# A change to a kernel

A Trainium2 kernel in Tile for eight cores. Each change is traced through the code before it is run; then its result is given, and at the end why.

## The inputs

From the reference program:

~~~python
D_MODEL = 2048
BATCH = 1
SEQ = 256
DEPTH = 1
NSA_HEADS = 8
NSA_GROUPS = 2
NSA_HPG = NSA_HEADS // NSA_GROUPS
NSA_HD = 128
CMP_LEN = 32
CMP_STRIDE = 16
CMP_HID = 256
SLC_LEN = 64
SLC_TOPK = 16
WINDOW = 512
Q_BLOCK = 128
ML_HEADS = 4
ML_DQK = 128
ML_DV = 256
ML_CHUNK = 64
ML_CONV = 4
D_FF = 5632
FFN_CONV = 3
ALPHA = (2 * DEPTH) ** 0.25
BETA = (8 * DEPTH) ** -0.25
LN_EPS = 1e-5
NEG_INF = -1e30
IN_SIZES = (NSA_HEADS * NSA_HD, 3 * 2 * NSA_GROUPS * NSA_HD, 3 * NSA_HEADS,
            2 * ML_HEADS * ML_DQK, ML_HEADS * ML_DV, 2 * ML_HEADS, ML_HEADS * ML_DV, 2 * D_MODEL)
IN_COLS = (NSA_HEADS * NSA_HD + 3 * 2 * NSA_GROUPS * NSA_HD + 3 * NSA_HEADS
           + 2 * ML_HEADS * ML_DQK + ML_HEADS * ML_DV + 2 * ML_HEADS + ML_HEADS * ML_DV + 2 * D_MODEL)
kernel_name = "nsa_mlstm_convffn_hybrid"
_drawn_inputs = setup_float32
def setup_float32(seed: int = 0) -> dict:
    key = jax.random.key(0)
    ks = jax.random.split(key, 24)
    def nrm(k, shape, scale):
        return jax.random.normal(k, shape, jnp.float32) * scale
    d = D_MODEL
    ml_qk_w = 2 * ML_HEADS * ML_DQK
    f_bias = jnp.linspace(3.0, 6.0, ML_HEADS)[None, :] + nrm(ks[9], (DEPTH, ML_HEADS), 0.1)
    i_bias = nrm(ks[10], (DEPTH, ML_HEADS), 0.1)
    return {
        "x": nrm(ks[0], (BATCH, SEQ, d), 1.0),
        "c": nrm(ks[1], (BATCH, d), 1.0),
        "w_ada": nrm(ks[2], (DEPTH, d, 6 * d), d ** -0.5),
        "b_ada": nrm(ks[3], (DEPTH, 6 * d), 0.01),
        "w_in": nrm(ks[4], (DEPTH, d, IN_COLS), d ** -0.5),
        "cmp_pe": nrm(ks[5], (DEPTH, 2, CMP_LEN, NSA_HD), 0.02),
        "cmp_w1": nrm(ks[6], (DEPTH, 2, CMP_LEN * NSA_HD, CMP_HID), (CMP_LEN * NSA_HD) ** -0.5),
        "cmp_w2": nrm(ks[7], (DEPTH, 2, CMP_HID, NSA_HD), CMP_HID ** -0.5),
        "ml_conv_w": nrm(ks[8], (DEPTH, ML_CONV, ml_qk_w), ML_CONV ** -0.5),
        "ml_conv_b": nrm(ks[11], (DEPTH, ml_qk_w), 0.01),
        "ml_gate_b": jnp.concatenate([i_bias, f_bias], axis=-1),
        "ml_norm_g": 1.0 + nrm(ks[12], (DEPTH, ML_HEADS * ML_DV), 0.02),
        "w_br_nsa": nrm(ks[13], (DEPTH, NSA_HEADS * NSA_HD, d), (NSA_HEADS * NSA_HD) ** -0.5),
        "w_br_ml": nrm(ks[14], (DEPTH, ML_HEADS * ML_DV, d), (ML_HEADS * ML_DV) ** -0.5),
        "w_o": nrm(ks[15], (DEPTH, d, d), BETA * d ** -0.5),
        "w_up": nrm(ks[16], (DEPTH, d, 2 * D_FF), d ** -0.5),
        "ffn_conv_w": nrm(ks[17], (DEPTH, FFN_CONV, D_FF), FFN_CONV ** -0.5),
        "ffn_conv_b": nrm(ks[18], (DEPTH, D_FF), 0.01),
        "w_down": nrm(ks[19], (DEPTH, D_FF, d), BETA * D_FF ** -0.5),
        "ln_g": 1.0 + nrm(ks[20], (DEPTH, 2, d), 0.02),
        "ln_b": nrm(ks[21], (DEPTH, 2, d), 0.01),
    }
def setup_float32(seed=0):
    import zlib
    import numpy as np
    out = dict(_drawn_inputs(seed))
    spreads = {}
    factors = {'b_ada': 6.782,
     'cmp_pe': 198.59,
     'ml_conv_b': 23.334,
     'ml_norm_g': 92.963,
     'ffn_conv_b': 22.893,
     'ln_b': 3.865}
    for name, (base, spread) in spreads.items():
        noise = np.random.default_rng([zlib.crc32(name.encode()), seed]).standard_normal(out[name].shape)
        drawn = base * np.exp(spread * noise) if base else spread * noise
        out[name] = __import__('jax').numpy.asarray(drawn.astype(out[name].dtype))
    for name, factor in factors.items():
        out[name] = (out[name] * factor).astype(out[name].dtype)
    return out
def setup_inputs():
    return {k: jnp.asarray(v).astype(jnp.bfloat16) for k, v in setup_float32(0).items()}
~~~

## The kernel

This version passes the check below.

~~~python
import numpy as np
from concourse import mybir, bass
F32 = mybir.dt.float32
BF = mybir.dt.bfloat16
ACT = mybir.ActivationFunctionType
OP = mybir.AluOpType
AX = mybir.AxisListType
EIGHT = ("core_a", "core_b", "hbm")
ALPHA = float(2 ** 0.25)
SCALE = float(128 ** -0.5)
EPS = 1e-5
NEG = -1e30
GROUPS = [list(range(8))]
def input_shard_spec():
    return {
        "cmp_w1": (None, "core_a", ("core_b", "hbm"), None),
        "cmp_pe": (None, "core_a", ("core_b", "hbm"), None),
        "ml_conv_w": (None, None, ("core_b", "hbm")),
        "ml_conv_b": (None, ("core_b", "hbm")),
        "w_br_nsa": (None, None, EIGHT),
        "w_br_ml": (None, None, EIGHT),
        "w_o": (None, EIGHT, None),
        "ffn_conv_w": (None, None, EIGHT),
        "ffn_conv_b": (None, EIGHT),
        "w_down": (None, EIGHT, None),
    }
def _core_table():
    out = np.zeros((8, 128, 804), np.float32)
    part = np.arange(128)
    tok_in = part % 32
    keys = np.arange(256)
    blocks = np.arange(15)
    for r in range(8):
        tok = 32 * r + tok_in
        out[r, :, 0:256] = np.where(keys[None] <= tok[:, None], 0.0, NEG)
        valid = (16 * blocks + 31)[None] <= tok[:, None]
        out[r, :, 256:271] = np.where(valid, 0.0, NEG)
        out[r, :, 272:287] = valid
        out[r, :, 288:544] = keys[None] == tok[:, None]
        for half in range(2):
            src = half * 128 + part
            out[r, :, 544 + 128 * half:672 + 128 * half] = src[:, None] == tok[None]
        flag = 1.0 if r >= 4 else 0.0
        out[r, :, 800] = flag
        out[r, :, 801] = 1.0 - flag
        out[r, :, 802] = 1.0 - 2.0 * flag
    return out.reshape(8 * 128, 804)
def _static_f32():
    out = np.zeros((128, 388), np.float32)
    p = np.arange(128)
    out[:, 0:128] = (p[:, None] % 16 == p[None] % 16) / 8.0
    out[:, 128:256] = np.eye(128)
    out[:, 256:260] = p[:, None] // 32 == np.arange(4)[None]
    out[0:4, 260:388] = np.arange(4)[:, None] == p[None] // 32
    return out
def _static_bf16():
    out = np.zeros((128, 1392), np.float32)
    p = np.arange(128)
    out[:, 0:128] = np.eye(128)
    wide = np.zeros((128, 240), np.float32)
    wide[p, 112 + p % 16] = 0.5
    out[:, 128:368] = wide
    row = np.arange(64)
    for m in range(8):
        out[0:64, 368 + 128 * m:496 + 128 * m] = row[:, None] == 8 * (p[None] // 16) + m
    return out
def kernel(tc, ins, outs):
    import contextlib
    import ml_dtypes
    nc = tc.nc
    out = outs[0]
    tbl_core = nc.inline_tensor(_core_table().astype(ml_dtypes.bfloat16), name="tblcore")
    tbl_f32 = nc.inline_tensor(_static_f32(), name="tblfull")
    tbl_bf = nc.inline_tensor(_static_bf16().astype(ml_dtypes.bfloat16), name="tblhalf")
    with contextlib.ExitStack() as stack:
        P = stack.enter_context(tc.sbuf_pool(name="main", bufs=1))
        BIG = stack.enter_context(tc.sbuf_pool(name="big", bufs=1))
        PS = stack.enter_context(tc.psum_pool(name="ps", bufs=8))
        def sb(shape, dt, name, **kw):
            return P.tile(shape, dt, name=name, **kw)
        def ps(shape, name, dt=F32):
            return PS.tile(shape, dt, name=name, tag="bank")
        pid = nc.sync.partition_id()
        spid = nc.scalar.partition_id()
        gpid = nc.gpsimd.partition_id()
        vpid = nc.vector.partition_id()
        mod1_all = sb([128, 8, 4], F32, "mod1_all")
        a_all = sb([128, 8, 2, 256], BF, "a_all")
        b_all = sb([128, 8, 2, 256], BF, "b_all")
        c_all = sb([128, 8, 2, 32], BF, "c_all")
        h_all = sb([128, 8, 60], F32, "h_all")
        yn_all = sb([128, 8, 8, 32], BF, "yn_all")
        ym_all = sb([128, 8, 8, 32], BF, "ym_all")
        mod2_all = sb([64, 128], BF, "mod2_all")
        a_flat = a_all[:].rearrange("p r g t -> p (r g t)")
        b_flat = b_all[:].rearrange("p r g t -> p (r g t)")
        r1_all = [a_flat[:, 2048 * t:2048 * t + 2048] for t in range(2)]
        r2_all = r1_all
        h2_all = b_flat.rearrange("p (t r k q) -> p t r k q", t=2, r=8, k=16)
        fin_all = [b_flat[:, 2048 * t:2048 * t + 2048].rearrange("p (r f) -> p r f", r=8) for t in range(2)]
        shared = [mod1_all, a_all, b_all, c_all, h_all, yn_all, ym_all, mod2_all]
        cc = stack.enter_context(tc.collective(
            replica_groups=GROUPS, shared_outs=[t[:] for t in shared], sems=24))
        sems = iter(cc.sems)
        def share(dst, src, **pattern):
            sem = next(sems)
            inc = cc.remote_dma_broadcast_einops(dst, src, remote_sem=sem, **pattern)
            trig = cc.last_trigger
            cc.wait_inc(sem, inc, acquire=[dst])
            return trig
        def dep(a, b):
            tc.add_manual_dep(a.ins, b.ins.name, mybir.DependencyInfo(mybir.DependencyClass.Sync, mybir.DependencyReason.DATA),
                              reason="hold bulk loads behind an exchange")
        bulk = []
        def ld(dst, src, after=None, **kw):
            ins_ = nc.sync.dma_start(out=dst, in_=src, **kw)
            if after is not None:
                dep(ins_, after)
            elif len(bulk) >= 3:
                dep(ins_, bulk[-3])
            bulk.append(ins_)
        mhalf = sb([128, 1], F32, "mhalf")
        nc.gpsimd.memset(mhalf[:], -0.5)
        cw = ins["ffn_conv_w"][0]
        cb = ins["ffn_conv_b"][0]
        c_sb = sb([16, 128], BF, "c_sb")
        nc.scalar.dma_start(out=c_sb[:], in_=ins["c"][0].rearrange("(k p) -> k p", p=128))
        ca = sb([20, 128], BF, "ca")
        for j in range(2):
            nc.scalar.dma_start(out=ca[16 + 2 * j:18 + 2 * j, :],
                                in_=ins["b_ada"][0].rearrange("(s c) -> s c", s=6)[j, bass.ds(spid * 256, 256)].rearrange("(h p) -> h p", p=128))
        cst = sb([128, 1392], BF, "cst")
        nc.scalar.dma_start(out=cst[:, 0:368], in_=tbl_bf[:, 0:368])
        flag_bf = sb([128, 4], BF, "flag_bf")
        nc.scalar.dma_start(out=flag_bf[:], in_=tbl_core[bass.ds(spid * 128, 128), 800:804])
        ident = cst[:, 0:128]
        pick = cst[:, 128:368]
        rows = sb([26, 128], BF, "rows")
        rowl = sb([32, 128], BF, "rowl")
        nc.gpsimd.memset(rowl[:], 0.0)
        cw = ins["ffn_conv_w"][0]
        cb = ins["ffn_conv_b"][0]
        nc.scalar.dma_start(out=rows[0:8, :], in_=ins["ml_conv_w"][0].rearrange("j (b p) -> (j b) p", p=128))
        nc.scalar.dma_start(out=rows[8:10, :], in_=ins["ml_conv_b"][0].rearrange("(b p) -> b p", p=128))
        nc.gpsimd.dma_start(out=rows[10:18, :], in_=ins["cmp_pe"][0, 0])
        nc.gpsimd.dma_start(out=rows[18:26, :], in_=ins["ml_norm_g"][0].rearrange("(k p) -> k p", p=128))
        xh = [P.tile([128, 2048], BF, name=f"xh{t}", tag=f"xh{t}") for t in range(2)]
        x_sb = [P.tile([128, 2048], BF, name=f"x_sb{t}", tag=f"part{t}") for t in range(2)]
        xr = ins["x"][0].rearrange("(t p) d -> p t d", p=128)
        for t in range(2):
            ld(x_sb[t][:], xr[:, t, :])
        ada = ins["w_ada"][0].rearrange("(k p) (s c) -> p k s c", p=128, s=6)
        ada1 = [BIG.tile([128, 16, 256], BF, name=f"ada1_{s}", offset=s * 8192) for s in range(2)]
        for s in range(2):
            for h in range(2):
                ld(ada1[s][:, 8 * h:8 * h + 8, :], ada[:, 8 * h:8 * h + 8, s, bass.ds(pid * 256, 256)])
        w_in = ins["w_in"][0].rearrange("(k p) c -> p k c", p=128)
        def unit(off, name, offset, after=None):
            w = BIG.tile([128, 16, 256], BF, name=name, offset=offset)
            for h in range(2):
                ld(w[:, 8 * h:8 * h + 8, :], w_in[:, 8 * h:8 * h + 8, bass.ds(off, 256)], after if h == 0 else None)
            return w
        ge = lambda n: (pid + (8 - n)) // 8
        wA = unit(pid * 256 + 1024 + ge(3) * 256 + ge(4) * 280, "wA", 16384)
        gb = sb([4, 2], BF, "gb")
        nc.gpsimd.dma_start(out=gb[:], in_=ins["ml_gate_b"][0].rearrange("(s h) -> h s", s=2), allow_slow_non_contiguous=True)
        ct = sb([16, 128], F32, "ct")
        nc.scalar.activation(ct[:], c_sb[:], ACT.Tanh, scale=0.5)
        ch = sb([16, 128], F32, "ch")
        nc.vector.tensor_scalar(ch[:], c_sb[:], 0.5, None, OP.mult)
        nc.vector.scalar_tensor_tensor(ca[0:16, :], ct[:], 1.0, ch[:], OP.add, OP.mult)
        pc_ = ps([128, 20], "pc_", BF)
        nc.tensor.transpose(pc_[:], ca[:], ident[0:20, 0:20])
        cT = sb([128, 16], BF, "cT")
        nc.vector.tensor_copy(cT[:], pc_[:, 0:16])
        bada1 = sb([128, 2, 2], F32, "bada1")
        nc.vector.tensor_copy(bada1[:].rearrange("p s h -> p (s h)"), pc_[:, 16:20])
        for t in range(2):
            st = sb([128, 4, 6], F32, f"xst{t}")
            for j in range(4):
                nc.vector.bn_stats(st[:, j, :], x_sb[t][:, 512 * j:512 * j + 512])
            mv = sb([128, 2], F32, f"xmv{t}")
            nc.vector.bn_aggr(mv[:], st[:].rearrange("p a b -> p (a b)"))
            rs = sb([128, 1], F32, f"xrs{t}")
            nc.vector.tensor_scalar(rs[:], mv[:, 1:2], EPS, None, OP.add)
            nc.gpsimd.tensor_tensor(rs[:], rs[:], mhalf[:], OP.pow)
            nc.vector.tensor_scalar(xh[t][:], x_sb[t][:], mv[:, 0:1], rs[:], OP.subtract, OP.mult)
        pcol = ps([128, 26], "pcol", BF)
        nc.tensor.transpose(pcol[:], rows[:], ident[0:26, 0:26])
        cols = sb([128, 26], F32, "cols")
        nc.vector.tensor_copy(cols[:], pcol[:])
        taps = cols[:, 0:8].rearrange("p (j b) -> p b j", b=2)
        tapb = cols[:, 8:10]
        peT = cols[:, 10:18]
        ng = cols[:, 18:26]
        flags = sb([128, 4], F32, "flags")
        nc.vector.tensor_copy(flags[:], flag_bf[:])
        tapf = sb([128, 2, 4], F32, "tapf")
        nc.vector.tensor_scalar(tapf[:], taps, flags[:, 0:1], None, OP.mult)
        nc.vector.tensor_scalar(tapf[:, :, 3:4], tapf[:, :, 3:4], flags[:, 1:2], None, OP.add)
        tapbh = sb([128, 2], F32, "tapbh")
        nc.vector.tensor_scalar(tapbh[:], tapb, flags[:, 0:1], 0.5, OP.mult, OP.mult)
        diag = sb([128, 2, 4, 128], BF, "diag")
        for b in range(2):
            for j in range(4):
                nc.gpsimd.tensor_scalar(diag[:, b, j, :], ident, tapf[:, b, j:j + 1], None, OP.mult)
        xT = []
        for g in range(4):
            pt = ps([128, 4, 256], f"xT{g}", BF)
            xT.append(pt)
        pm = ps([128, 4], "pm")
        for t in range(2):
            for g in range(4):
                for i in range(4):
                    k = 4 * g + i
                    nc.tensor.transpose(xT[g][:, i, 128 * t:128 * t + 128], xh[t][:, 128 * k:128 * k + 128], ident)
            for h in range(2):
                for k in range(16):
                    nc.tensor.matmul(pm[:, 2 * t + h:2 * t + h + 1], ada1[t][:, k, 128 * h:128 * h + 128], cT[:, k:k + 1],
                                     start=(k == 0), stop=(k == 15))
        mod1 = sb([128, 4], F32, "mod1")
        nc.vector.tensor_tensor(mod1[:, 0:2], pm[:, 0:2], bada1[:, 0, :], OP.add)
        t_mod1 = nc.vector.scalar_tensor_tensor(mod1[:, 2:4], pm[:, 2:4], 1.0, bada1[:, 1, :], OP.add, OP.add)
        share(mod1_all[:], mod1[:], repeat="R p f -> S p R f")
        core = sb([128, 804], BF, "core")
        stat = sb([128, 388], F32, "stat")
        wB = unit(pid * 256 + 1792 + ge(1) * 256 + ge(3) * 792, "wB", 24576, t_mod1)
        wC = unit(pid * 256 + ge(4) * 3616, "wC", 32768)
        ld(core[:], tbl_core[bass.ds(pid * 128, 128), :])
        ld(stat[:], tbl_f32[:])
        ld(cst[:, 368:1392], tbl_bf[:, 368:1392])
        cw1 = P.tile([128, 8, 256], BF, name="cw1", tag="cw1")
        ld(cw1[:], ins["cmp_w1"][0, 0].rearrange("(p h) c -> h p c", h=128))
        cw2 = sb([128, 2, 2, 128], BF, "cw2")
        ld(cw2[:], ins["cmp_w2"][0].rearrange("v (h p) d -> p v h d", p=128))
        hT = P.tile([128, 16, 256], BF, name="hT", tag="hT")
        order = [0, 4, 5, 1, 6, 2, 7, 3, 12, 8, 13, 9, 14, 10, 15, 11]
        for k in order:
            sc = mod1_all[:, k // 2, 2 + k % 2:3 + k % 2]
            sh = mod1_all[:, k // 2, k % 2:k % 2 + 1]
            if (k // 4) % 2 == 0:
                nc.scalar.activation(hT[:, k, :], xT[k // 4][:, k % 4, :], ACT.Identity, bias=sh, scale=sc)
            else:
                nc.vector.tensor_scalar(hT[:, k, :], xT[k // 4][:, k % 4, :], sc, sh, OP.mult, OP.add)
        def project_t(dst, w):
            for b in range(2):
                for n, k in enumerate(order):
                    nc.tensor.matmul(dst[:, b, :], w[:, k, 128 * b:128 * b + 128], hT[:, k, :], start=(n == 0), stop=(n == 15))
        ub = sb([128, 2, 259], BF, "ub")
        nc.gpsimd.memset(ub[:, :, 0:3], 0.0)
        for b in range(2):
            psA = ps([128, 256], "psA")
            for n, k in enumerate(order):
                nc.tensor.matmul(psA[:], wA[:, k, 128 * b:128 * b + 128], hT[:, k, :], start=(n == 0), stop=(n == 15))
            nc.scalar.copy(ub[:, b, 3:259], psA[:])
        psB = ps([128, 2, 256], "psB")
        def project_b(t):
            for k in range(16):
                nc.tensor.matmul(psB[:, t, :], hT[:, k, 128 * t:128 * t + 128], wB[:, k, :], start=(k == 0), stop=(k == 15))
        project_b(0)
        at = P.tile([128, 2, 256], F32, name="at", tag="sm0")
        ah = P.tile([128, 2, 256], F32, name="ah", tag="sm1")
        a_snd = P.tile([128, 2, 256], BF, name="a_snd", tag="mg")
        for b in range(2):
            psF = ps([128, 256], "psF")
            for j in range(4):
                nc.tensor.matmul(psF[:], diag[:, b, j, :], ub[:, b, j:j + 256], start=(j == 0), stop=(j == 3))
            nc.scalar.activation(at[:, b, :], psF[:], ACT.Tanh, bias=tapbh[:, b:b + 1], scale=0.5)
            nc.vector.tensor_scalar(ah[:, b, :], psF[:], 0.5, tapbh[:, b:b + 1], OP.mult, OP.add)
            nc.vector.tensor_scalar(at[:, b, :], at[:, b, :], flags[:, 2:3], 1.0, OP.max, OP.add)
            t_a = nc.vector.tensor_tensor(a_snd[:, b, :], at[:, b, :], ah[:, b, :], OP.mult)
        share(a_all[:], a_snd[:], repeat="R p b t -> S p R b t")
        wD = [unit(pid * 256 + 5664 + 2048 * i, f"wD{i}", 40960 + 8192 * i, t_a if i == 0 else None) for i in range(2)]
        project_b(1)
        b_snd = P.tile([128, 2, 256], BF, name="b_snd", tag="h2")
        for t in range(2):
            nc.vector.tensor_copy(b_snd[:, t, :], psB[:, t, :])
        share(b_all[:], b_snd[:], repeat="R p t c -> S p R t c")
        psC = ps([128, 2, 256], "psC")
        project_t(psC, wC)
        c_snd = sb([128, 8, 2, 32], BF, "c_snd")
        nc.scalar.copy(c_snd[:].rearrange("p s b t -> p b s t"), psC[:].rearrange("p b (s t) -> p b s t", s=8))
        share(c_all[:].rearrange("p r b t -> p r (b t)"), c_snd[:].rearrange("p s b t -> p s (b t)"), rearrange="R p S f -> S p R f")
        wbn = BIG.tile([128, 8, 256], BF, name="wbn", offset=0)
        ld(wbn[:], ins["w_br_nsa"][0].rearrange("(k p) c -> p k c", p=128))
        wbm = BIG.tile([128, 8, 256], BF, name="wbm", offset=4096)
        ld(wbm[:], ins["w_br_ml"][0].rearrange("(k p) c -> p k c", p=128))
        wo = BIG.tile([128, 2, 2048], BF, name="wo", offset=8192)
        for h in range(2):
            ld(wo[:, h, :], ins["w_o"][0].rearrange("(k p) c -> p k c", p=128)[:, h, :])
        ada2 = []
        for s in range(4):
            w = BIG.tile([128, 16, 256], BF, name=f"ada2_{s}", offset=(61440, 69632, 16384, 24576)[s])
            for h in range(2):
                ld(w[:, 8 * h:8 * h + 8, :], ada[:, 8 * h:8 * h + 8, 2 + s, bass.ds(pid * 256, 256)])
            ada2.append(w)
        xo = sb([128, 2, 256], BF, "xo")
        for t in range(2):
            ld(xo[:, t, :], ins["x"][0, bass.ds(pid * 16 + 128 * t, 16), :].rearrange("p (c f) -> c p f", c=8))
        lnv = sb([128, 4, 256], BF, "lnv")
        for i in range(2):
            for j, nm in enumerate(("ln_g", "ln_b")):
                ld(lnv[:, 2 * j + i, :], ins[nm][0, i].rearrange("(c f) -> c f", c=8).unsqueeze(1).to_broadcast([8, 16, 256]))
        small = []
        for j in range(4):
            small.append(nc.gpsimd.dma_start(out=rowl[24 + 2 * j:26 + 2 * j, :],
                                in_=ins["b_ada"][0].rearrange("(s c) -> s c", s=6)[2 + j, bass.ds(gpid * 256, 256)].rearrange("(h p) -> h p", p=128)))
        for j in range(3):
            small.append(nc.gpsimd.dma_start(out=rowl[6 * j:6 * j + 5, :], in_=cw[j, 0:640].rearrange("(k p) -> k p", p=128)))
            small.append(nc.gpsimd.dma_start(out=rowl[6 * j + 5:6 * j + 6, 0:64], in_=cw[j, 640:704].unsqueeze(0)))
        small.append(nc.gpsimd.dma_start(out=rowl[18:23, :], in_=cb[0:640].rearrange("(k p) -> k p", p=128)))
        small.append(nc.gpsimd.dma_start(out=rowl[23:24, 0:64], in_=cb[640:704].unsqueeze(0)))
        for ins_ in small:
            dep(ins_, t_a)
        blk = sb([128, 8, 2, 15], BF, "blk")
        a5 = a_all[:].rearrange("p r g (n s q) -> p r g n s q", s=2, q=8)
        kv = vpid // 4
        jh = (vpid % 4) // 2
        jl = vpid % 2
        src5 = a5[:, bass.ds(kv, 1), :, bass.ds(jh, 15), bass.ds(jl, 1), :]
        for g in range(2):
            nc.vector.tensor_tensor(blk[:, :, g, :].rearrange("p q n -> p n q"),
                                    src5[:, :, g, :, :, :].rearrange("p o n s q -> p (o n s) q"),
                                    peT.unsqueeze(1).to_broadcast([128, 15, 8]), OP.add)
        psH = ps([128, 2, 30], "psH")
        for hh in range(2):
            for q in range(8):
                nc.tensor.matmul(psH[:, hh, :], cw1[:, q, 128 * hh:128 * hh + 128], blk[:, q, :, :].rearrange("p g n -> p (g n)"),
                                 start=(q == 0), stop=(q == 7))
        h_snd = sb([128, 60], F32, "h_snd")
        nc.vector.tensor_copy(h_snd[:], psH[:].rearrange("p a b -> p (a b)"))
        share(h_all[:], h_snd[:], repeat="R p f -> S p R f")
        gif = sb([128, 2, 8], F32, "gif")
        nc.vector.tensor_copy(gif[:], b_all[:, 7, :, 0:8])
        identf = stat[:, 128:256]
        psI = ps([4, 2, 256], "psI")
        for s in range(2):
            for t in range(2):
                nc.tensor.transpose(psI[:, s, 128 * t:128 * t + 128], gif[:, t, 4 * s:4 * s + 4], identf)
        psGs = ps([128, 24], "psGs")
        for t in range(2):
            nc.tensor.matmul(psGs[:], core[:, 544 + 128 * t:672 + 128 * t], b_all[:, 2, t, 0:24], start=(t == 0), stop=(t == 1))
        tg = sb([128, 2, 4, 3], F32, "tg")
        nc.scalar.activation(tg[:].rearrange("p g h b -> p (g h b)"), psGs[:], ACT.Tanh, scale=0.5)
        tgm = sb([128, 6, 4], F32, "tgm")
        for g in range(2):
            nc.vector.tensor_tensor(tgm[:, 3 * g:3 * g + 3, :], tg[:, g, :, :].rearrange("p h b -> p b h"),
                                    stat[:, 256:260].unsqueeze(1).to_broadcast([128, 3, 4]), OP.mult)
        gat = sb([128, 6], F32, "gat")
        nc.vector.tensor_reduce(gat[:], tgm[:], AX.X, OP.add)
        gt = [sb([128, 2, 256], BF, f"gt{i}") for i in range(2)]
        def merge_gate(i, b):
            pD = ps([128, 256], f"psD{i}{b}")
            for n, k in enumerate(order):
                nc.tensor.matmul(pD[:], wD[i][:, k, 128 * b:128 * b + 128], hT[:, k, :], start=(n == 0), stop=(n == 15))
            nc.scalar.activation(gt[i][:, b, :], pD[:], ACT.Tanh, scale=0.5)
        mask = core[:, 0:256]
        qo = sb([128, 2, 2, 32], BF, "qo")
        nc.vector.tensor_copy(qo[:], a_all[:, 4:6, :, bass.ds(vpid * 32, 32)])
        psM = ps([128, 256], "psM")
        for m in range(4):
            nc.tensor.matmul(psM[32 * m:32 * m + 32, :], qo[:, m // 2, m % 2, :], a_all[:, 6 + m // 2, m % 2, :], start=True, stop=True)
        gbf = sb([4, 2], F32, "gbf")
        nc.vector.tensor_copy(gbf[:], gb[:])
        fr = sb([4, 256], F32, "fr")
        nc.vector.tensor_scalar(fr[:], psI[:, 1, :], gbf[:, 1:2], None, OP.add)
        fa = sb([4, 256], F32, "fa")
        nc.vector.scalar_tensor_tensor(fa[:], fr[:], -1.0, fr[:], OP.mult, OP.max)
        fe = sb([4, 256], F32, "fe")
        nc.scalar.activation(fe[:], fa[:], ACT.Exp, scale=-1.0)
        fl = sb([4, 256], F32, "fl")
        nc.scalar.activation(fl[:], fe[:], ACT.Ln, bias=1.0)
        merge_gate(0, 0)
        h1 = sb([128, 2, 60], F32, "h1")
        nc.vector.tensor_reduce(h1[:], h_all[:].rearrange("p (v j) f -> p v f j", v=2), AX.X, OP.add)
        hx = sb([128, 2, 60], F32, "hx")
        nc.vector.tensor_tensor(hx[:], h1[:], h1[:], OP.mult)
        nc.vector.tensor_scalar(hx[:], hx[:], 0.044715, 1.0, OP.mult, OP.add)
        nc.vector.tensor_tensor(hx[:], hx[:], h1[:], OP.mult)
        nc.scalar.activation(hx[:], hx[:], ACT.Tanh, scale=float(np.sqrt(2.0 / np.pi)))
        nc.vector.tensor_scalar(h1[:], h1[:], 0.5, None, OP.mult)
        gel = sb([128, 2, 2, 2, 15], BF, "gel")
        nc.vector.scalar_tensor_tensor(gel[:].rearrange("p v h g n -> p v (h g n)"), hx[:], 1.0, h1[:], OP.add, OP.mult)
        psK = ps([128, 30], "psK")
        for hh in range(2):
            nc.tensor.matmul(psK[:], cw2[:, 0, hh, :], gel[:, 0, hh].rearrange("p g n -> p (g n)"), start=(hh == 0), stop=(hh == 1))
        kcT = sb([128, 2, 15], BF, "kcT")
        nc.vector.tensor_copy(kcT[:].rearrange("p g n -> p (g n)"), psK[:])
        psV = ps([15, 2, 128], "psV")
        for g in range(2):
            for hh in range(2):
                nc.tensor.matmul(psV[:, g, :], gel[:, 1, hh, g, :], cw2[:, 1, hh, :], start=(hh == 0), stop=(hh == 1))
        vc = sb([15, 2, 128], BF, "vc")
        nc.vector.tensor_copy(vc[:], psV[:])
        lf = sb([4, 256], F32, "lf")
        nc.vector.scalar_tensor_tensor(lf[:], fr[:], 0.0, fl[:], OP.min, OP.subtract)
        one4 = sb([4, 256], F32, "one4")
        nc.gpsimd.memset(one4[:], 1.0)
        rb = sb([4, 2, 256], F32, "rb")
        nc.vector.tensor_tensor_scan(rb[:, 1, :], one4[:], lf[:], 0.0, OP.mult, OP.add)
        nc.vector.scalar_tensor_tensor(rb[:, 0, :], psI[:, 0, :], gbf[:, 0:1], rb[:, 1, :], OP.add, OP.subtract)
        ynT = sb([128, 8, 32], BF, "ynT")
        soft = []
        for g in range(2):
            qg = c_all[:, 2 * g:2 * g + 2, :, :].rearrange("p r b t -> p (r b t)")
            psS = ps([128, 2, 256], f"psS{g}")
            for br in range(2):
                nc.tensor.matmul(psS[:, br, :], qg, a_all[:, 2 + br, g, :], start=True, stop=True)
            psSc = ps([128, 15], f"psSc{g}")
            nc.tensor.matmul(psSc[:], qg, kcT[:, g, :], start=True, stop=True)
            soft.append((psS, psSc))
        def softmax(g):
            psS, psSc = soft[g]
            sm = P.tile([128, 2, 256], F32, name=f"sm{g}", tag=f"sm{g}")
            smc = sb([128, 15], F32, f"smc{g}")
            mx = sb([128, 3], F32, f"mx{g}")
            for br in range(2):
                nc.vector.tensor_tensor_reduce(sm[:, br, :], psS[:, br, :], mask, 1.0, -3.0e38, OP.add, OP.max, mx[:, 1 + br:2 + br])
            nc.vector.tensor_tensor_reduce(smc[:], psSc[:], core[:, 256:271], 1.0, -1.0e29, OP.add, OP.max, mx[:, 0:1])
            nc.vector.tensor_scalar(mx[:], mx[:], -SCALE, None, OP.mult)
            den = sb([128, 3], F32, f"den{g}")
            pe_ = P.tile([128, 2, 256], F32, name=f"pexp{g}", tag=f"pexp{g}")
            pec = sb([128, 15], F32, f"pexpc{g}")
            for br in range(2):
                nc.scalar.activation(pe_[:, br, :], sm[:, br, :], ACT.Exp, bias=mx[:, 1 + br:2 + br], scale=SCALE, accum_out=den[:, 1 + br:2 + br])
            nc.scalar.activation(pec[:], smc[:], ACT.Exp, bias=mx[:, 0:1], scale=SCALE, accum_out=den[:, 0:1])
            rd = sb([128, 3], F32, f"rd{g}")
            nc.vector.tensor_scalar(den[:], den[:], 1.0e-30, None, OP.max)
            nc.vector.reciprocal(rd[:], den[:])
            co = sb([128, 3], F32, f"co{g}")
            nc.vector.scalar_tensor_tensor(co[:], gat[:, 3 * g:3 * g + 3], 1.0, rd[:], OP.add, OP.mult)
            pb = sb([128, 2, 256], BF, f"pb{g}")
            for br in range(2):
                nc.vector.tensor_scalar(pb[:, br, :], pe_[:, br, :], co[:, 1 + br:2 + br], 0.5, OP.mult, OP.mult)
            pbc = sb([128, 15], BF, f"pbc{g}")
            nc.vector.tensor_scalar(pbc[:], pec[:], co[:, 0:1], 0.5, OP.mult, OP.mult)
            return pb, pbc
        def turn(g, pb, pbc):
            psT = ps([128, 5, 128], f"psT{g}", BF)
            for br in range(2):
                for kt in range(2):
                    nc.tensor.transpose(psT[:, 2 * br + kt, :], pb[:, br, 128 * kt:128 * kt + 128], ident)
            nc.tensor.transpose(psT[0:15, 4, :], pbc[:], ident)
            pT = sb([128, 4, 128], BF, f"pT{g}")
            pTc = sb([15, 128], BF, f"pTc{g}")
            nc.scalar.copy(pT[:], psT[:, 0:4, :])
            nc.scalar.copy(pTc[:], psT[0:15, 4, :])
            return pT, pTc
        def weigh(g, pT, pTc):
            psO = ps([128, 128], f"psO{g}")
            for br in range(2):
                for kt in range(2):
                    nc.tensor.matmul(psO[:], b_all[:, br, kt, 128 * g:128 * g + 128], pT[:, 2 * br + kt, :], start=(br + kt == 0), stop=False)
            nc.tensor.matmul(psO[:], vc[:, g, :], pTc[:], start=False, stop=True)
            nc.vector.tensor_copy(ynT[:, 4 * g:4 * g + 4, :].rearrange("p h t -> p (h t)"), psO[:])
        pr0 = softmax(0)
        merge_gate(0, 1)
        psR = ps([128, 2, 256], "psR")
        nc.tensor.matmul(psR[:].rearrange("p a b -> p (a b)"), stat[0:4, 260:388], rb[:].rearrange("p a b -> p (a b)"), start=True, stop=True)
        rm = sb([128, 256], F32, "rm")
        mu = sb([128, 1], F32, "mu")
        nc.vector.tensor_tensor_reduce(rm[:], psR[:, 0, :], mask, 1.0, 0.0, OP.add, OP.max, mu[:])
        own = P.tile([128, 256], F32, name="own", tag="hm")
        bt = sb([128, 1], F32, "bt")
        nc.vector.tensor_tensor(own[:], psR[:, 1, :], core[:, 288:544], OP.mult)
        nc.vector.tensor_reduce(bt[:], own[:], AX.X, OP.add)
        nmu = sb([128, 1], F32, "nmu")
        nc.vector.tensor_scalar(nmu[:], mu[:], -1.0, None, OP.mult)
        nmt = sb([128, 1], F32, "nmt")
        nc.vector.tensor_tensor(nmt[:], nmu[:], bt[:], OP.subtract)
        wgt = sb([128, 256], F32, "wgt")
        nc.scalar.activation(wgt[:], rm[:], ACT.Exp, bias=nmu[:])
        flo = sb([128, 1], F32, "flo")
        nc.scalar.activation(flo[:], nmt[:], ACT.Exp)
        smt = sb([128, 256], BF, "smt")
        dn = sb([128, 1], F32, "dn")
        nc.vector.scalar_tensor_tensor(smt[:], psM[:], SCALE, wgt[:], OP.mult, OP.mult, accum_out=dn[:])
        merge_gate(1, 0)
        pr1 = softmax(1)
        t0 = turn(0, *pr0)
        psMT = ps([128, 2, 128], "psMT", BF)
        for kt in range(2):
            nc.tensor.transpose(psMT[:, kt, :], smt[:, 128 * kt:128 * kt + 128], ident)
        mT = sb([128, 2, 128], BF, "mT")
        nc.scalar.copy(mT[:], psMT[:])
        t1 = turn(1, *pr1)
        merge_gate(1, 1)
        psN = ps([128, 256], "psN")
        for m in range(4):
            for kt in range(2):
                nc.tensor.matmul(psN[32 * m:32 * m + 32, :], mT[:, kt, 32 * m:32 * m + 32], b_all[:, 3 + m, kt, :],
                                 start=(kt == 0), stop=(kt == 1))
        weigh(0, *t0)
        weigh(1, *t1)
        share(yn_all[:], ynT[:], repeat="R p k t -> S p R k t")
        nc.vector.scalar_tensor_tensor(dn[:], dn[:], -1.0, dn[:], OP.mult, OP.max)
        nc.vector.tensor_tensor(dn[:], dn[:], flo[:], OP.max)
        rdn = sb([128, 1], F32, "rdn")
        nc.vector.reciprocal(rdn[:], dn[:])
        hm = P.tile([128, 256], F32, name="hm", tag="hm")
        nc.vector.tensor_scalar(hm[:], psN[:], rdn[:], None, OP.mult)
        mst = sb([128, 6], F32, "mst")
        nc.vector.bn_stats(mst[:], hm[:])
        mmv = sb([128, 2], F32, "mmv")
        nc.vector.bn_aggr(mmv[:], mst[:])
        mrs = sb([128, 1], F32, "mrs")
        nc.vector.tensor_scalar(mrs[:], mmv[:, 1:2], EPS, None, OP.add)
        nc.gpsimd.tensor_tensor(mrs[:], mrs[:], mhalf[:], OP.pow)
        hn = sb([128, 256], BF, "hn")
        nc.vector.tensor_scalar(hn[:], hm[:], mmv[:, 0:1], mrs[:], OP.subtract, OP.mult)
        psY = ps([128, 2, 128], "psY", BF)
        for hf in range(2):
            nc.tensor.transpose(psY[:, hf, :], hn[:, 128 * hf:128 * hf + 128], ident)
        ngh = sb([128, 8], F32, "ngh")
        nc.vector.tensor_scalar(ngh[:], ng, 0.5, None, OP.mult)
        og = sb([128, 8, 32], F32, "og")
        nc.scalar.activation(og[:], c_all[:, 4:8, :, :].rearrange("p r b t -> p (r b) t"), ACT.Tanh, scale=0.5)
        nc.vector.scalar_tensor_tensor(og[:], og[:], 1.0, ngh[:].unsqueeze(2).to_broadcast([128, 8, 32]), OP.add, OP.mult)
        ymT = sb([128, 8, 32], BF, "ymT")
        for hf in range(2):
            nc.vector.tensor_tensor(ymT[:].rearrange("p (m h) t -> p m h t", h=2)[:, :, hf, :],
                                    psY[:, hf, :].rearrange("p (m t) -> p m t", m=4),
                                    og[:].rearrange("p (m h) t -> p m h t", h=2)[:, :, hf, :], OP.mult)
        share(ym_all[:], ymT[:], repeat="R p k t -> S p R k t")
        w_up = ins["w_up"][0].rearrange("(k p) (s c) -> p k s c", p=128, s=2)
        wup = [None] * 4
        def load_up(q):
            w = BIG.tile([128, 4, 2, 704], BF, name=f"wup{q}", offset=16384 + 11264 * q)
            for s in range(2):
                ld(w[:, :, s, :], w_up[:, 4 * q:4 * q + 4, s, bass.ds(pid * 704, 704)])
            wup[q] = w
        load_up(3)
        load_up(2)
        pcol2 = ps([128, 32], "pcol2", BF)
        nc.tensor.transpose(pcol2[:], rowl[:], ident[0:32, 0:32])
        coll = sb([128, 32], F32, "coll")
        nc.vector.tensor_copy(coll[:], pcol2[:])
        pm2 = ps([128, 8], "pm2")
        for s in (0, 1, 2, 3):
            for h in range(2):
                for k in range(16):
                    nc.tensor.matmul(pm2[:, 2 * s + h:2 * s + h + 1], ada2[s][:, k, 128 * h:128 * h + 128], cT[:, k:k + 1],
                                     start=(k == 0), stop=(k == 15))
        m2 = sb([128, 8], BF, "m2")
        nc.vector.tensor_tensor(m2[:, 0:4], pm2[:, 0:4], coll[:, 24:28], OP.add)
        nc.vector.scalar_tensor_tensor(m2[:, 4:6], pm2[:, 4:6], 1.0, coll[:, 28:30], OP.add, OP.add)
        nc.vector.tensor_tensor(m2[:, 6:8], pm2[:, 6:8], coll[:, 30:32], OP.add)
        pm2t = ps([8, 128], "pm2t", BF)
        nc.tensor.transpose(pm2t[:], m2[:], ident)
        m2t = sb([8, 128], BF, "m2t")
        nc.vector.tensor_copy(m2t[:], pm2t[:])
        share(mod2_all[:], m2t[:], repeat="R m f -> S (R m) f")
        load_up(1)
        load_up(0)
        wdn = []
        for k in range(6):
            w = BIG.tile([128, 2048], BF, name=f"wdn{k}", offset=61440 + 4096 * k)
            n = 128 if k < 5 else 64
            ld(w[0:n, :], ins["w_down"][0, 128 * k:128 * k + n, :])
            wdn.append(w)
        mg = P.tile([128, 2, 256], BF, name="mg", tag="mg")
        mtmp = []
        for i, (yall, w) in enumerate(((yn_all, wbn), (ym_all, wbm))):
            mm = P.tile([128, 2, 256], F32, name=f"mm{i}", tag=f"pexp{i}")
            for dh in range(2):
                pb_ = ps([128, 256], f"psBr{i}{dh}")
                for kt in range(8):
                    nc.tensor.matmul(pb_[:], w[:, kt, 128 * dh:128 * dh + 128], yall[:, :, kt, :], start=(kt == 0), stop=(kt == 7))
                nc.vector.scalar_tensor_tensor(mm[:, dh, :], gt[i][:, dh, :], 1.0, pb_[:], OP.add, OP.mult)
                if i == 1:
                    nc.vector.tensor_tensor(mg[:, dh, :], mtmp[0][:, dh, :], mm[:, dh, :], OP.add)
            mtmp.append(mm)
        def evacuate(dst, src, i):
            if i % 2 == 0:
                nc.scalar.copy(dst, src)
            else:
                nc.vector.tensor_copy(dst, src)
        def send_half(part, recv, t, h):
            share(recv[t][:, 1024 * h:1024 * h + 1024], part[t][:, 1024 * h:1024 * h + 1024], rearrange="R (S p) f -> S (R p) f")
        def gather(recv, t):
            z = ps([128, 256], "psZ")
            for c in range(8):
                nc.tensor.matmul(z[:], pick[:, 112 - 16 * c:240 - 16 * c], recv[t][:, 256 * c:256 * c + 256], start=(c == 0), stop=(c == 7))
            return z
        def norm(z, gain, dst, name):
            st6 = sb([128, 6], F32, name + "s")
            nc.vector.bn_stats(st6[:], z)
            yield
            mv = sb([128, 2], F32, name + "m")
            nc.vector.bn_aggr(mv[:], st6[:])
            nc.vector.scalar_tensor_tensor(mv[:, 1:2], mv[:, 0:1], mv[:, 0:1], mv[:, 1:2], OP.mult, OP.add)
            pq = ps([128, 2], "psq")
            nc.tensor.matmul(pq[:], stat[:, 0:128], mv[:], start=True, stop=True)
            yield
            mr = sb([128, 2], F32, name + "r")
            nv = sb([128, 1], F32, name + "v")
            nc.vector.tensor_copy(mr[:, 0:1], pq[:, 0:1])
            nc.vector.scalar_tensor_tensor(nv[:], mr[:, 0:1], mr[:, 0:1], pq[:, 1:2], OP.mult, OP.subtract)
            nc.vector.tensor_scalar(nv[:], nv[:], -1.0, EPS, OP.mult, OP.add)
            nc.gpsimd.tensor_tensor(mr[:, 1:2], nv[:], mhalf[:], OP.pow)
            nc.vector.scalar_tensor_tensor(dst, z, mr[:, 0:1], gain, OP.subtract, OP.mult)
            yield
            return mr[:, 1:2]
        def interleave(chains, lead):
            for _ in range(lead):
                next(chains[0], None)
            live = list(chains)
            while live:
                for g in list(live):
                    try:
                        next(g)
                    except StopIteration:
                        live.remove(g)
        part = [P.tile([128, 2048], BF, name=f"part{t}", tag=f"part{t}") for t in range(2)]
        for t in range(2):
            for n in range(4):
                po = ps([128, 512], "psWo")
                for dh in range(2):
                    nc.tensor.matmul(po[:], mg[:, dh, 128 * t:128 * t + 128], wo[:, dh, 512 * n:512 * n + 512], start=(dh == 0), stop=(dh == 1))
                evacuate(part[t][:, 512 * n:512 * n + 512], po[:], n)
                if n % 2 == 1:
                    send_half(part, r1_all, t, n // 2)
        vec = P.tile([128, 4, 256], F32, name="vec", tag="hT")
        for i in range(2):
            pv = ps([128, 4, 128], f"pv{i}")
            for j in range(4):
                m = 4 * i + j
                nc.tensor.matmul(pv[:, j, :], cst[0:64, 368 + 128 * m:496 + 128 * m], mod2_all[:], start=True, stop=True)
            nc.scalar.copy(vec[:, 2 * i:2 * i + 2, :].rearrange("p a b -> p (a b)"), pv[:].rearrange("p a b -> p (a b)"))
        V_G1, V_SH2, V_SC2, V_G2 = [vec[:, i, :] for i in range(4)]
        V_LG0, V_LG1, V_LB0, V_LB1 = [lnv[:, i, :] for i in range(4)]
        x1 = sb([128, 2, 256], F32, "x1")
        h2 = P.tile([128, 2, 256], BF, name="h2", tag="h2")
        h2s = sb([128, 2, 8, 2, 16], BF, "h2s")
        def chain1(t):
            z = gather(r1_all, t)
            zt = P.tile([128, 256], F32, name=f"zt{t}", tag=f"zt{t}")
            nc.vector.tensor_tensor(zt[:], z[:], V_G1, OP.mult)
            yield
            nc.vector.scalar_tensor_tensor(zt[:], xo[:, t, :], ALPHA, zt[:], OP.mult, OP.add)
            yield
            zg = P.tile([128, 256], F32, name=f"zg{t}", tag=f"sm{t}")
            r = yield from norm(zt[:], V_LG0, zg[:], f"n1{t}")
            nc.vector.scalar_tensor_tensor(x1[:, t, :], zg[:], r, V_LB0, OP.mult, OP.add)
            yield
            r = yield from norm(x1[:, t, :], V_SC2, zg[:], f"n2{t}")
            nc.vector.scalar_tensor_tensor(h2[:, t, :], zg[:], r, V_SH2, OP.mult, OP.add)
            yield
            psH2 = ps([128, 2, 128], f"psH2{t}", BF)
            for dh in range(2):
                nc.tensor.transpose(psH2[:, dh, :], h2[:, t, 128 * dh:128 * dh + 128], ident)
            for dh in range(2):
                evacuate(h2s[:, t, :, dh, :], psH2[:, dh, :].rearrange("q (c p) -> q c p", c=8), dh)
            share(h2_all[:, t].rearrange("p r k q -> p r (k q)"), h2s[:, t].rearrange("p c h q -> p (c h q)"), repeat="R p f -> S p R f")
        interleave([chain1(0), chain1(1)], 4)
        act = sb([128, 6, 256], BF, "act")
        def ffn_tile(j, pa, pg):
            n = pa.shape[0]
            up = P.tile([128, 258], BF, name=f"up{j}", tag="up", bufs=2)
            nc.gpsimd.memset(up[0:n, 0:2], 0.0)
            nc.scalar.copy(up[0:n, 2:258], pa)
            cv = P.tile([128, 256], F32, name=f"cv{j}", tag="cv", bufs=2)
            nc.vector.tensor_scalar(cv[0:n], up[0:n, 0:256], coll[0:n, 0 + j:1 + j], coll[0:n, 18 + j:19 + j], OP.mult, OP.add)
            nc.vector.scalar_tensor_tensor(cv[0:n], up[0:n, 1:257], coll[0:n, 6 + j:7 + j], cv[0:n], OP.mult, OP.add)
            nc.vector.scalar_tensor_tensor(cv[0:n], up[0:n, 2:258], coll[0:n, 12 + j:13 + j], cv[0:n], OP.mult, OP.add)
            th = P.tile([128, 256], F32, name=f"th{j}", tag="th", bufs=2)
            nc.scalar.activation(th[0:n], cv[0:n], ACT.Tanh, scale=0.5)
            nc.vector.scalar_tensor_tensor(cv[0:n], th[0:n], 1.0, cv[0:n], OP.add, OP.mult)
            nc.vector.tensor_tensor(act[0:n, j, :], cv[0:n], pg, OP.mult)
        pu = ps([128, 256], "psU5")
        for t in range(2):
            for s in range(2):
                for k in range(16):
                    nc.tensor.matmul(pu[64 * s:64 * s + 64, 128 * t:128 * t + 128], wup[k // 4][:, k % 4, s, 640:704],
                                     h2_all[:, t, :, k, :], start=(k == 0), stop=(k == 15))
        g5 = sb([64, 256], F32, "g5")
        nc.vector.tensor_copy(g5[:], pu[64:128, :])
        ffn_tile(5, pu[0:64, :], g5[:])
        for j in range(5):
            pu = ps([128, 2, 256], "psU")
            for s in range(2):
                for k in range(16):
                    nc.tensor.matmul(pu[:, s, :], wup[k // 4][:, k % 4, s, 128 * j:128 * j + 128], h2_all[:, :, :, k, :], start=(k == 0), stop=(k == 15))
            ffn_tile(j, pu[:, 0, :], pu[:, 1, :])
        part2 = [P.tile([128, 2048], BF, name=f"partd{t}", tag=f"part{t}") for t in range(2)]
        def down(p, t, j, q):
            n = 64 if j == 5 else 128
            nc.tensor.matmul(p[:], act[0:n, j, 128 * t:128 * t + 128], wdn[j][0:n, 512 * q:512 * q + 512], start=(j == 5), stop=(j == 4))
        def down_done(p, t, q):
            evacuate(part2[t][:, 512 * q:512 * q + 512], p[:], q)
            if q % 2 == 1:
                send_half(part2, r2_all, t, q // 2)
        pd = [ps([128, 512], "psDn") for _ in range(4)]
        for j in (5, 0, 1, 2, 3):
            for q in range(4):
                down(pd[q], 0, j, q)
        for q in range(4):
            down(pd[q], 0, 4, q)
            down_done(pd[q], 0, q)
        for q in range(4):
            p = ps([128, 512], "psDn")
            for j in (5, 0, 1, 2, 3, 4):
                down(p, 1, j, q)
            down_done(p, 1, q)
        def chain2(t):
            z = gather(r2_all, t)
            zt = P.tile([128, 256], F32, name=f"zf{t}", tag=f"zt{t}")
            nc.vector.tensor_tensor(zt[:], z[:], V_G2, OP.mult)
            yield
            nc.vector.scalar_tensor_tensor(zt[:], x1[:, t, :], ALPHA, zt[:], OP.mult, OP.add)
            yield
            zg = P.tile([128, 256], F32, name=f"zh{t}", tag=f"sm{t}")
            r = yield from norm(zt[:], V_LG1, zg[:], f"n3{t}")
            fs = sb([128, 256], BF, f"fs{t}")
            nc.vector.scalar_tensor_tensor(fs[:], zg[:], r, V_LB1, OP.mult, OP.add)
            share(fin_all[t], fs[:], repeat="R q f -> S q R f")
            for c in range(8):
                eng = (nc.sync, nc.scalar)[c % 2]
                eng.dma_start(out=out[0, 128 * t:128 * t + 128, 256 * c:256 * c + 256].rearrange("(r p) f -> p r f", p=16),
                              in_=fin_all[t][16 * c:16 * c + 16, :, :])
        interleave([chain2(0), chain2(1)], 20)
~~~

## The check

Each version is built for the chip and then run in the instruction-level simulator with its race detector on. The run must end, and the outputs must be finite and agree with the reference within bounds. A version can fail by a data race, a semaphore race, a deadlock, NaN or inf, wrong values, a read of memory that it has not written, or a refusal by the build. The simulator fills memory that was never written with NaN and refuses most reads of bytes that still belong to an earlier tile. Tile gives a tile its slot at its first write; tiles of one tag take their slots in the order in which the code first writes them, while other ready work may be reordered; a deadlock over slots is found when the kernel is built.

## Change 1, to the kernel above

~~~diff
--- before.py
+++ after.py
@@ -126,9 +126,8 @@
         c_sb = sb([16, 128], BF, "c_sb")
         nc.scalar.dma_start(out=c_sb[:], in_=ins["c"][0].rearrange("(k p) -> k p", p=128))
         ca = sb([20, 128], BF, "ca")
-        for j in range(2):
-            nc.scalar.dma_start(out=ca[16 + 2 * j:18 + 2 * j, :],
-                                in_=ins["b_ada"][0].rearrange("(s c) -> s c", s=6)[j, bass.ds(spid * 256, 256)].rearrange("(h p) -> h p", p=128))
+        nc.scalar.dma_start(out=ca[16:20, :].rearrange("(s h) p -> s h p", h=2),
+                            in_=ins["b_ada"][0].rearrange("(s c) -> s c", s=6)[0:2, bass.ds(spid * 256, 256)].rearrange("s (h p) -> s h p", p=128))
         cst = sb([128, 1392], BF, "cst")
         nc.scalar.dma_start(out=cst[:, 0:368], in_=tbl_bf[:, 0:368])
         flag_bf = sb([128, 4], BF, "flag_bf")
@@ -270,6 +269,12 @@
             nc.vector.tensor_scalar(at[:, b, :], at[:, b, :], flags[:, 2:3], 1.0, OP.max, OP.add)
             t_a = nc.vector.tensor_tensor(a_snd[:, b, :], at[:, b, :], ah[:, b, :], OP.mult)
         share(a_all[:], a_snd[:], repeat="R p b t -> S p R b t")
+        nc.sync.dma_start(out=rowl[24:32, :].rearrange("(s h) p -> s h p", h=2),
+                          in_=ins["b_ada"][0].rearrange("(s c) -> s c", s=6)[2:6, bass.ds(pid * 256, 256)].rearrange("s (h p) -> s h p", p=128))
+        nc.sync.dma_start(out=rowl[0:15, :].rearrange("(j k) p -> j k p", j=3), in_=cw[:, 0:640].rearrange("j (k p) -> j k p", p=128))
+        nc.sync.dma_start(out=rowl[15:18, 0:64], in_=cw[:, 640:704])
+        nc.sync.dma_start(out=rowl[18:23, :], in_=cb[0:640].rearrange("(k p) -> k p", p=128))
+        nc.sync.dma_start(out=rowl[23:24, 0:64], in_=cb[640:704].unsqueeze(0))
         wD = [unit(pid * 256 + 5664 + 2048 * i, f"wD{i}", 40960 + 8192 * i, t_a if i == 0 else None) for i in range(2)]
         project_b(1)
         b_snd = P.tile([128, 2, 256], BF, name="b_snd", tag="h2")
@@ -301,17 +306,6 @@
         for i in range(2):
             for j, nm in enumerate(("ln_g", "ln_b")):
                 ld(lnv[:, 2 * j + i, :], ins[nm][0, i].rearrange("(c f) -> c f", c=8).unsqueeze(1).to_broadcast([8, 16, 256]))
-        small = []
-        for j in range(4):
-            small.append(nc.gpsimd.dma_start(out=rowl[24 + 2 * j:26 + 2 * j, :],
-                                in_=ins["b_ada"][0].rearrange("(s c) -> s c", s=6)[2 + j, bass.ds(gpid * 256, 256)].rearrange("(h p) -> h p", p=128)))
-        for j in range(3):
-            small.append(nc.gpsimd.dma_start(out=rowl[6 * j:6 * j + 5, :], in_=cw[j, 0:640].rearrange("(k p) -> k p", p=128)))
-            small.append(nc.gpsimd.dma_start(out=rowl[6 * j + 5:6 * j + 6, 0:64], in_=cw[j, 640:704].unsqueeze(0)))
-        small.append(nc.gpsimd.dma_start(out=rowl[18:23, :], in_=cb[0:640].rearrange("(k p) -> k p", p=128)))
-        small.append(nc.gpsimd.dma_start(out=rowl[23:24, 0:64], in_=cb[640:704].unsqueeze(0)))
-        for ins_ in small:
-            dep(ins_, t_a)
         blk = sb([128, 8, 2, 15], BF, "blk")
         a5 = a_all[:].rearrange("p r g (n s q) -> p r g n s q", s=2, q=8)
         kv = vpid // 4
@@ -656,13 +650,14 @@
         act = sb([128, 6, 256], BF, "act")
         def ffn_tile(j, pa, pg):
             n = pa.shape[0]
+            tap = [coll[0:n, i:i + 1] for i in ((15, 16, 17) if j == 5 else (j, 5 + j, 10 + j))]
             up = P.tile([128, 258], BF, name=f"up{j}", tag="up", bufs=2)
             nc.gpsimd.memset(up[0:n, 0:2], 0.0)
             nc.scalar.copy(up[0:n, 2:258], pa)
             cv = P.tile([128, 256], F32, name=f"cv{j}", tag="cv", bufs=2)
-            nc.vector.tensor_scalar(cv[0:n], up[0:n, 0:256], coll[0:n, 0 + j:1 + j], coll[0:n, 18 + j:19 + j], OP.mult, OP.add)
-            nc.vector.scalar_tensor_tensor(cv[0:n], up[0:n, 1:257], coll[0:n, 6 + j:7 + j], cv[0:n], OP.mult, OP.add)
-            nc.vector.scalar_tensor_tensor(cv[0:n], up[0:n, 2:258], coll[0:n, 12 + j:13 + j], cv[0:n], OP.mult, OP.add)
+            nc.vector.tensor_scalar(cv[0:n], up[0:n, 0:256], tap[0], coll[0:n, 18 + j:19 + j], OP.mult, OP.add)
+            nc.vector.scalar_tensor_tensor(cv[0:n], up[0:n, 1:257], tap[1], cv[0:n], OP.mult, OP.add)
+            nc.vector.scalar_tensor_tensor(cv[0:n], up[0:n, 2:258], tap[2], cv[0:n], OP.mult, OP.add)
             th = P.tile([128, 256], F32, name=f"th{j}", tag="th", bufs=2)
             nc.scalar.activation(th[0:n], cv[0:n], ACT.Tanh, scale=0.5)
             nc.vector.scalar_tensor_tensor(cv[0:n], th[0:n], 1.0, cv[0:n], OP.add, OP.mult)
~~~

### Trace

1. The diff, in order.
   - Hunk 1: two scalar-queue loads of `ca[16:18]` and `ca[18:20]` become one load of `ca[16:20, :]` viewed `(s h) p -> s h p`.
   - Hunk 2: five `nc.sync.dma_start` calls into `rowl` are added after the `a_all` share, at rows 24:32, 0:15, 15:18 (64 columns), 18:23 and 23:24 (64 columns).
   - Hunk 3: the `small` list of gpsimd loads into `rowl` goes, with its `dep(ins_, t_a)` edges.
   - Hunk 4: `ffn_tile` takes its taps from `coll` columns 15, 16, 17 for j=5, else j, 5+j, 10+j.
   - No PSUM tile, pool tag or explicit semaphore changes.

2. Hunk 1, values. The source is `b_ada` as [6, 2048], rows 0:2, columns `spid*256` to +256, viewed [2, 2, 128]. Element (s, h, p) is b_ada[s*2048 + spid*256 + 128h + p]. The destination (s, h, p) is row 16+2s+h. The old loop put j=0 in rows 16 and 17 and j=1 in rows 18 and 19, with h inside. The row contents agree, and `bada1` reads `pc_[:, 16:20]` as (s h), which matches. The highest offset is s=1, core 7: 2048+1792+255 = 4095, inside the 12288 columns.

3. Hunk 1, the destination's form. Does a split partition dim address the right bytes? As written the view is [[2 rows, 2], [1 row, 2], [1, 128]]. The Trainium skill's DMA page warns that an SBUF-side pattern whose non-leading dim steps whole partitions builds but mis-addresses, because the partition comes from dim 0 only. Taken literally, rows 17 and 19 of `ca` would stay unwritten, and the transpose of all 20 rows would read them. The example given there is the transposed view `(k p) f -> p k f`, in which the partition order is permuted. Here the order is kept: the outer step of 2 rows equals 2 times the inner step of 1 row, so the two dims describe exactly the run [1 row, 4], and the pattern folds to [[row, 4], [1, 128]]. Whether the builder folds it before lowering is not printed. This remains a live risk.

4. Evidence on the same matter in the unchanged code. `ld(xo[:, t, :], ...rearrange("p (c f) -> c p f", c=8))` pairs a [128, 256] destination with an [8, 16, 256] source, and the `lnv` loads do likewise. So the builder does reconcile sides whose dims are cut differently over one partition run. That does not prove folding of an explicit split: those destinations keep 128 partitions in dim 0. It shows only that the two sides need not share a shape, so a folded destination beside an unfolded [2, 2, 128] source is expressible.

5. Hunk 2, first load. Rows 24:32 as (s h), s=0..3. The source is `b_ada` rows 2:6, with `pid` replacing `gpid`. `pid` comes from `nc.sync.partition_id()`, the issuing engine, so the register belongs to the right sequencer. First trip: s=0, h=0, row 24 holds section 2. Last: s=3, h=1, row 31 holds section 5. The old code wrote 24+2j+h from section 2+j, the same rows. `coll[:, 24:28]`, `28:30` and `30:32` are unchanged.

6. Hunk 2, taps. `rowl[0:15]` viewed (j k), j=3, gives k=5 and row 5j+k. The source `cw[:, 0:640]` viewed [3, 5, 128] gives tap j, block k. The first row 0 is tap 0 block 0; middle row 7 is tap 1 block 2; row 14 is tap 2 block 4. `rowl[15:18, 0:64]` takes `cw[:, 640:704]`, a [3, 64] pair, so row 15+j is the tail of tap j. The input spec shards `ffn_conv_w` and `ffn_conv_b` eight ways, 704 columns per core, so no index runs out. Rows 18:23 and 23 are as before. All 32 rows are covered, without overlap between loads.

7. Hunk 4 against that layout. For j=0 the taps are columns 0, 5, 10; for j=2, columns 2, 7, 12; for j=4, columns 4, 9, 14. Each is 5*tap + j, as loaded. For j=5 the columns are 15, 16, 17 with n=64, so partitions 0:64 of the tail. Bias `18+j` for j=5 is column 23. A stale old index anywhere? The three convolution lines are the only tap readers, and all now use `tap`. Each operand is an fp32 [n, 1] SBUF scalar starting at partition 0, legal on VectorE.

8. Unwritten bytes in `rowl`. Rows 15:18 and 23 get 64 of 128 columns. `nc.gpsimd.memset(rowl[:], 0.0)` covers the rest before the transpose `pcol2`. Memset and the loads are on different engines; Tile tracks the write-after-write through the tile history and the later read by `nc.tensor.transpose(pcol2[:], rowl[:], ...)`. No manual wait is needed.

9. Removed waits. The edges `dep(ins_, t_a)` carry the reason "hold bulk loads behind an exchange": pacing. Nothing written by `t_a` (`a_snd`) is read by these loads, whose sources are kernel inputs. Their loss lets the loads issue sooner, and `rowl` is its own bufs=1 tile with no earlier occupant. `t_a` is still used by `wD`. The new calls bypass `ld`, so `bulk[-3]` is not shifted.

10. Neighbours on the sync queue. The five loads stand between `wC`/constants and `wD`. The bulk loads may wait on earlier bulk loads; the new ones depend for their data only on the memset. The memset depends on nothing from sync, so no cycle forms. Descriptors are few: contiguous runs of 64 or 128 bf16, with no cast or transpose, so the sync queue may issue them. `allow_slow_non_contiguous` is not needed, since the last dim is contiguous on both sides.

11. Weighing. Values, rows, ordering and zero fill all agree. The riskiest access is the split destination at `ca[16:20, :].rearrange("(s h) p -> s h p", h=2)` and its two `rowl` siblings. If a simulator takes the partition from dim 0 alone, rows 17 and 19 of `ca` stay unwritten; a builder check on it would be H. Because each split is order-preserving over consecutive partitions and equals one uniform partition step, the forecast is that it addresses the intended rows and the version passes, with that doubt kept.

Verdict before the run: it passes the check (chance of passing: 62 in 100).

### Result

The version read memory that it had not written, or went out of bounds.

~~~text
concourse.bass_interp.WorkerFailure: Worker process crashed during simulation: 1 (exit code 1), 2 (exit code 1), 3 (exit code 1), 4 (exit code 1), 5 (exit code 1), 6 (exit code 1), 7 (exit code 1)
Worker 1 raised ValueError: ca_126: access pattern [[256, 2], [1, 256]] at element offset 2048, with 2-byte elements, spans bytes [0, 512) of each partition, counted from the tensor's first byte there, but the tensor's bytes there are [0, 256). On trn2 a run past the end does not wrap into the next partition: it lands on whatever is allocated after the tensor in the same one. Keep the access inside the tensor, or allocate one tensor that covers the whole range
(The other workers' errors are in this exception's `raised`, and on stderr.)
~~~

## Trying a fix

Step 3 found it. In `[[256, 2], [1, 256]]` at offset 2048 (row 16 of `ca`), dim 0 keeps only s; h and p merge into 512 bytes, past the 256-byte row. The `rowl[24:32]` and `rowl[0:15]` views repeat the slip. Each destination needs all its rows in dim 0.

~~~diff
--- before.py
+++ after.py
@@ -127,5 +127,5 @@
         nc.scalar.dma_start(out=c_sb[:], in_=ins["c"][0].rearrange("(k p) -> k p", p=128))
         ca = sb([20, 128], BF, "ca")
-        nc.scalar.dma_start(out=ca[16:20, :].rearrange("(s h) p -> s h p", h=2),
+        nc.scalar.dma_start(out=ca[16:20, :],
                             in_=ins["b_ada"][0].rearrange("(s c) -> s c", s=6)[0:2, bass.ds(spid * 256, 256)].rearrange("s (h p) -> s h p", p=128))
         cst = sb([128, 1392], BF, "cst")
@@ -270,7 +270,7 @@
             t_a = nc.vector.tensor_tensor(a_snd[:, b, :], at[:, b, :], ah[:, b, :], OP.mult)
         share(a_all[:], a_snd[:], repeat="R p b t -> S p R b t")
-        nc.sync.dma_start(out=rowl[24:32, :].rearrange("(s h) p -> s h p", h=2),
+        nc.sync.dma_start(out=rowl[24:32, :],
                           in_=ins["b_ada"][0].rearrange("(s c) -> s c", s=6)[2:6, bass.ds(pid * 256, 256)].rearrange("s (h p) -> s h p", p=128))
-        nc.sync.dma_start(out=rowl[0:15, :].rearrange("(j k) p -> j k p", j=3), in_=cw[:, 0:640].rearrange("j (k p) -> j k p", p=128))
+        nc.sync.dma_start(out=rowl[0:15, :], in_=cw[:, 0:640].rearrange("j (k p) -> j k p", p=128))
         nc.sync.dma_start(out=rowl[15:18, 0:64], in_=cw[:, 640:704])
         nc.sync.dma_start(out=rowl[18:23, :], in_=cb[0:640].rearrange("(k p) -> k p", p=128))
~~~

The plain destinations step one row in dim 0 over 4, 8 and 15 partitions, with 128 elements inside each row. The sources still deliver rows in the same order, and the `xo` load already pairs a two-dim destination with a three-dim source. The new risk is that the builder cuts the destination to match the source and merges it again, since these rows are exactly one block long. The `xo` precedent makes a pass likely. Chance of passing: 84 in 100.

The patched version passed the check.

The pass confirms that plain two-dim destinations beside three-dim DRAM sources are accepted, and that rows, taps and biases arrive in the order the readers expect. The patched version was not run on a chip. The patch cures the fault and gives up no part of the change: all merged loads stay, with no added wait. The three edits ran together, so the run does not show that each `rowl` edit was needed on its own.

## Why change 1 failed

The deciding rule is that a DMA takes the partition of an SBUF operand from dim 0 alone, and every later dim runs inside that partition. It comes from the Trainium skill's DMA page, which reports such patterns as measured on trn2, landing in unrelated SBUF bytes. Before the change, each load in the loops filled one run of consecutive rows through an unsplit slice such as `ca[16 + 2 * j:18 + 2 * j, :]`.

The trace in hindsight. Step 3 went wrong. It had the rule and its consequence, then set them aside because "the two dims describe exactly the run [1 row, 4], and the pattern folds to [[row, 4], [1, 128]]". That fold was assumed. The page's wording covers any non-leading dim that steps whole partitions, and `h` in this split is such a dim. The same strides also allow the other fold, because one row of `ca` is exactly as long as `p`.

Step 4 read the `xo` load correctly: it proves nothing about a split SBUF side, but a plain destination may stand beside a source cut differently. The patched version rests on that.

Steps 2, 5 and 6 counted rows as if the split worked: step 2's "The row contents agree" fails for rows 17 and 19, and step 7's "as loaded" rests on step 6. By the dim 0 rule `rowl[24:32]` starts runs only in partitions 24, 26, 28 and 30, and `rowl[0:15]` only in 0, 5 and 10, so "All 32 rows are covered" was false. Step 11 repeated the error in "Values, rows, ordering and zero fill all agree"; it named the split as the riskiest access but still forecast a pass.

To carry over. When small DMAs are merged by splitting the partition dim of an SBUF source or destination, as in `(s h) p -> s h p`, check that only dim 0 steps partitions. An order-preserving split is not exempt, whereas a split on the DRAM side with a plain destination passed here.
